# A change to a kernel

A Trainium2 kernel in raw Bass. Each change is traced through the code before it is run; then its result is given, and at the end why.

## The inputs

From the reference program:

~~~python
D_MODEL = 1024
BATCH = 1
SEQ = 256
DEPTH = 2
F32 = jnp.float32
EPS = 1e-6
MEM_LEN = 256
MAX_POS_OFFSET = 1024
SSM_WIDTH = 512
SSM_GROUP = 16
SSM_GROUPS = SSM_WIDTH // SSM_GROUP
SSM_STATE = 64
DT_MIN = 1e-3
DT_MAX = 1e-1
ATT_HEAD_DIM = 64
ATT_SLOTS = 4
DIL_PAIRS = ((128, 1), (512, 4), (2048, 16))
N_DIL = len(DIL_PAIRS)
ATT_HEADS = ATT_SLOTS * N_DIL
ATT_WIDTH = ATT_HEADS * ATT_HEAD_DIM
ATT_OUT = ATT_SLOTS * ATT_HEAD_DIM
BLOCK = 128
ROPE_THETA = 10000.0
X_HEADS = 4
X_HEAD_DIM = 128
X_WIDTH = X_HEADS * X_HEAD_DIM
N_BRANCH = 3
IN_COLS = SSM_WIDTH + 3 * ATT_WIDTH + X_WIDTH + N_BRANCH * D_MODEL
D_FF = 2816
N_EXPERTS = 8
TOP_K = 2
D_FF_EXPERT = 3584
N_DENSE = (DEPTH + 1) // 2
N_MOE = DEPTH // 2
kernel_name = 'hybrid_s5_dilated_memory_moe_block'
~~~

The reference program's inputs, by name, type and shape:

~~~text
x: float32 [1, 256, 1024]
mem: float32 [1, 256, 1024]
positions: int32 [1, 256]
norm_mix: float32 [2, 1024]
w_in: float32 [2, 1024, 6400]
ssm_a_re: float32 [2, 32, 64]
ssm_a_im: float32 [2, 32, 64]
ssm_log_dt: float32 [2, 32]
ssm_b_re: float32 [2, 32, 64, 16]
ssm_b_im: float32 [2, 32, 64, 16]
ssm_c_re: float32 [2, 32, 16, 64]
ssm_c_im: float32 [2, 32, 16, 64]
ssm_d: float32 [2, 512]
ssm_w_glu: float32 [2, 512, 1024]
w_ssm_out: float32 [2, 512, 1024]
att_q_norm: float32 [2, 64]
att_k_norm: float32 [2, 64]
w_att_out: float32 [2, 256, 1024]
norm_mem: float32 [2, 1024]
w_mem_kv: float32 [2, 1024, 1024]
mem_q_norm: float32 [2, 128]
mem_k_norm: float32 [2, 128]
w_mem_out: float32 [2, 512, 1024]
w_o: float32 [2, 1024, 1024]
norm_ffn: float32 [2, 1024]
ffn_w_gate: float32 [1, 1024, 2816]
ffn_w_up: float32 [1, 1024, 2816]
ffn_w_down: float32 [1, 2816, 1024]
moe_w_router: float32 [1, 1024, 8]
moe_w_gate: float32 [1, 8, 1024, 3584]
moe_w_up: float32 [1, 8, 1024, 3584]
moe_w_down: float32 [1, 8, 3584, 1024]
~~~

## The kernel

This version passes the check below. Parts that the changes do not touch are left out, as marked.

~~~python
import math
from contextlib import ExitStack
import numpy as np
import concourse.bass as bass
from concourse import mybir
F32 = mybir.dt.float32
F32R = mybir.dt.float32r
I32 = mybir.dt.int32
ALU = mybir.AluOpType
ACT = mybir.ActivationFunctionType
AX = mybir.AxisListType
P = 128
BANK = 512
NEG = -1e30
EPS = 1e-6
TWO_PI = 2 * math.pi
# ... lines 17 to 21 left out
def decoder_trunk(nc, x_in, mem_in, positions, norm_mix, w_in, a_re, a_im, log_dt, b_re, b_im,
# ... lines 23 to 25 left out
    _, SEQ, D = x_in.shape
    MEM = mem_in.shape[1]
    L = norm_mix.shape[0]
    C = SEQ // P
    KD = D // P
    COLS = w_in.shape[2]
    GROUPS, STATE = a_re.shape[1:]
    GCH = b_re.shape[3]
    SSM = GROUPS * GCH
    KS = SSM // P
    NJ = GROUPS * STATE // P
# ... lines 37 to 42 left out
    AW = HEADS * HD
    XD = g_mq.shape[1]
    XW = w_mem_kv.shape[2] // 2
    XH = XW // XD
    Q0, K0, V0, MQ0, GATE0 = SSM, SSM + AW, SSM + 2 * AW, SSM + 3 * AW, SSM + 3 * AW + XW
    FF = ffn_gate.shape[2]
# ... lines 49 to 52 left out
    KT = TILE // BANK
# ... lines 54 to 58 left out
    NF = FF // 256
# ... lines 60 to 66 left out
    def sem(name):
        if name not in sems:
            sems[name] = ctx.enter_context(nc.semaphore(name))
        return sems[name]
    def buffers(stack):
        return lambda name, shape, dt=F32: stack.enter_context(nc.sbuf_tensor(name, shape, dt))
    with ctx:
        sb = buffers(ctx)
        ps = ctx.enter_context(nc.psum_tensor("ps", [P, 8, BANK], F32))
        def renamed(name, shape, dt):
            with ExitStack() as place:
                return place.enter_context(nc.sbuf_tensor(name, shape, dt))
# ... lines 79 to 83 left out
        hT = sb("hT", [P, KD, SEQ])
# ... lines 85 to 89 left out
        ident = sb("ident", [P, P])
        ones = sb("ones", [P, P])
        before = sb("before", [P, P])
# ... lines 93 to 103 left out
        half_pi = sb("half_pi", [P, 1])
# ... lines 105 to 124 left out
        bT = mb("bT", [P, NJ // 4, 2, P])
        gT_lo = renamed("gT_lo", [P, KS, SEQ], F32R)
        cT = mb("cT", [P, NJ, 2, 2 * GCH])
# ... lines 128 to 130 left out
        spT = mb("spT", [P, 8, NJ])
        dt16 = mb("dt16", [NJ, 2])
# ... lines 133 to 136 left out
        scale_mq = mb("scale_mq", [P, C, XH])
        stat = mb("stat", [P, 8, 4])
# ... lines 139 to 144 stand in the diff
        sb1 = buffers(first)
        invf = sb1("invf", [P, HD // 2])
# ... lines 147 to 150 left out
        first.close()
        late = ExitStack()
        lb = buffers(late)
        squares = ExitStack()
        t1 = buffers(squares)("t1", [P, 2, C, AW])
        t2 = buffers(squares)("t2", [P, 2, C, AW])
# ... lines 157 to 196 left out
        def spread(a, axis, n):
            a = a.unsqueeze(axis)
            shape = list(a.shape)
# ... lines 200 to 206 left out
        TABLE_PIECES = ((0, 2), (2, NJ))
        def table(t, j0, j1):
            return t[:, j0:j1, :].rearrange("p j t -> p (j t)")
# ... lines 210 to 215 left out
        oT = (xT_hi[:, 0:2], xT_lo[:, 0:2])
        omem = z[:, :, MQ0:MQ0 + XW]
# ... lines 218 to 230 stand in the diff
            t = [blocks(w_mem_kv[l], KT * i, KT * i + KT, BANK * n, BANK * n + BANK)
                 for n in range(2) for i in range(2)]
# ... lines 233 to 248 left out
        def tile_uses():
            uses, col, mid = [], 0, 0
# ... lines 251 to 285 left out
        assert (SSM_COLS + 1) * BANK >= GATE0 and len(FILL) == UNITS + 2
        BATCHES = (("h", KD // 2), ("ssm", 1), ("b", 2), ("c", 2), ("u", KS // 2), ("qk", HEADS // 2), ("mem_qk", XH),
                   ("att_out", 1), ("mem_out", XH // 2), ("merged", KD // 2), ("ffn", KD // 2))
# ... lines 289 to 295 stand in the diff
        params = sem("params_loaded")
        lrates = [sem(f"layer_rates_loaded{l}") for l in range(L)]
        lparams = [sem(f"layer_params_loaded{l}") for l in range(L)]
        N_SMALL = 7
        BASE = [0, MIX_TILES + FFN_TILES]
        ctx.enter_context(nc.allow_non_contiguous_dma(reason="gains and skips by channel: small"))
# ... lines 302 to 317 stand in the diff
            def load(n, src, shift=0, blocks_=None, cols_=slice(None)):
                if n >= R:
# ... lines 320 to 325 left out
                v = ring[:, n % R, :].rearrange("p (k n) -> p k n", k=blocks_ or src.shape[1])
                sp.dma_start(v[:, :, cols_], src).then_inc(full[n % R], 16)
# ... lines 328 to 378 left out
            def moe_src(e, f, i):
                w = (moe_gate, moe_gate, moe_up, moe_up)[i]
                src = w[0].rearrange("e k n -> (e k) n")[
                    bass.ds(e * D + (i % 2) * KT * P, KT * P), bass.ds(f * BANK, BANK)]
                return src.rearrange("(k p) n -> p k n", p=P)
            def moe_down_src(e, f, i):
                src = moe_down[0].rearrange("e k n -> (e k) n")[
# ... lines 386 to 417 left out
        def _(pool):
            built = sem("pool_chain")
            n = [0]
            def chain(ins):
                n[0] += 1
                ins.then_inc(built, 1)
# ... lines 424 to 442 left out
            def rsqrt_mean(dst, src, count, of, done, eps=EPS):
                pool.wait_ge(*of)
                chain(nc.gpsimd.tensor_scalar(src, src, 1.0 / count, eps, ALU.mult, ALU.add))
                nc.gpsimd.tensor_tensor(dst, src, half_neg[:, 0:src.shape[1]], ALU.pow).then_inc(done, 1)
# ... lines 447 to 454 stand in the diff
                        for g in range(NG):
# ... lines 456 to 458 left out
                for v in range(NJ // 2):
                    w = wv[v % 2]
                    pool.wait_ge(sem("states_turned"), NJ // 2 * l + v + 1)
# ... lines 462 to 466 left out
                           (sem("mk_squared"), l + 1), sem("mk_rs"))
# ... lines 468 to 473 stand in the diff
            used = [0]
            def batch(ins, wait=None):
                if wait:
                    pe.wait_ge(*wait)
                if tr[0] >= 4:
                    pe.wait_ge(sem("transposed_used"), tr[0] - 3)
                col = 0
                for a in ins:
                    o = ps[0:a.shape[1], 4 + tr[0] % 4, col:col + a.shape[0]]
                    last = nc.tensor.transpose(o, a, ident[0:a.shape[0], 0:a.shape[0]])
                    col += a.shape[0]
                tr[0] += 1
                last.then_inc(sem("transposed"), 1)
# ... lines 487 to 501 left out
            def part(n, i, tiles, lhs, k_tile, width=BANK, between=None):
                pair = 2 * (acc[0] % 2)
                if acc[0] >= 2 and i == 0:
                    pe.wait_ge(sem("columns_used"), acc[0] - 1)
                split = len(lhs) == 2
                if split:
                    w_hi, w_lo = split_weights(n + i, width)
                else:
                    w = tile(n + i, width)
                for c in range(C):
                    for k in range(k_tile):
                        kk = i * k_tile + k
                        o, t = ps[:, pair + c, 0:width], slice(c * P, (c + 1) * P)
                        first, end = kk == 0, kk == tiles * k_tile - 1
                        if split:
                            last = split_product(o, lhs[0][:, kk, t], lhs[1][:, kk, t], w_hi[:, k, :], w_lo[:, k, :],
                                                 first, end)
                        else:
                            last = nc.tensor.matmul(o, lhs[0][:, kk, t], w[:, k, :], start=first, stop=end,
                                                    skip_group_check=True)
                    if c == 0 and between is not None:
                        between()
                if i < tiles - 1:
                    last.then_inc(sem("middle_tiles_used"), 1)
                else:
                    acc[0] += 1
                    last.then_inc(sem("columns_done"), 1)
            def columns(n, tiles, lhs, k_tile, width=BANK):
                for i in range(tiles):
                    part(n, i, tiles, lhs, k_tile, width)
# ... lines 532 to 544 left out
            def block_pairs(src, k0, k1, wait):
                for k in range(k0, k1, 2):
                    batch([src[:, c, (k + i) * P:(k + i + 1) * P] for i in range(2) for c in range(C)], wait)
            def mixer(l):
                n = BASE[l]
                if l == 0:
                    pe.wait_ge(sem("ident_ready"), 1)
                    pe.wait_ge(sem("mem_loaded"), 16)
                    for k in range(0, KD, 2):
                        batch([h[:, c, (k + i) * P:(k + i + 1) * P] for i in range(2) for c in range(C)])
                        if k == 0:
                            pe.wait_ge(sem("par_loaded"), 16 * 6)
                            nc.tensor.transpose(ps[:, 0, 0:NPAR], par_rows[:], ident[0:NPAR, 0:NPAR]).then_inc(
# ... lines 558 to 564 stand in the diff
                    else:
                        pe.wait_ge(sem("memT_scaled"), 1)
                    part(n, i, 2, memory, KT)
                block_pairs(x, 0, KD, (sem("x_loaded"), 16) if l == 0 else (sem("x_ready"), 1))
                part(n + 2, 0, 2, memory, KT)
                if l == 0:
                    coefficients()
                part(n + 2, 1, 2, memory, KT)
# ... lines 573 to 585 stand in the diff
                part(n + 2, 0, 2, (hT,), KT)
                pe.wait_ge(sem("transposed_used"), tr[0])
                def rotated_input(v):
                    if v > 0:
                        pe.wait_ge(sem("bu_used"), NJ // 2 * l + v)
                    for i in range(2):
                        j = 2 * v + i
                        o = 32 * (j % 4)
                        for r in range(2):
                            last = nc.tensor.matmul(ps[:, 4 + i, r * SEQ:(r + 1) * SEQ], bT[o:o + 32, j // 4, r, :],
                                                    uT[o:o + 32, j // 4, :], start=True, stop=True)
                    last.then_inc(sem("bu_done"), 1)
                def state_output(v):
                    pe.wait_ge(sem("states_ready"), NJ // 2 * l + v + 1)
# ... lines 600 to 617 left out
                def head_blocks(src, o, count, wait):
                    for i in range(0, count, 2):
                        batch([src[:, c, o + (i + d) * P:o + (i + d + 1) * P] for d in range(2) for c in range(C)], wait)
# ... lines 621 to 626 left out
                def scores(u):
# ... lines 628 to 635 left out
                    for g in range(NG):
                        hd = g * SLOTS + s
                        o = HD * (hd % 2)
                        bank, col = 4 + g * nk // BANK, g * nk % BANK
# ... lines 640 to 664 left out
                for s in range(UNITS + 2):
# ... lines 666 to 678 left out
                    if s < len(FILL):
# ... lines 680 to 684 left out
                        elif t == "transposes":
# ... lines 686 to 688 left out
                            for q in range(KS):
                                for c in range(C):
                                    col = (q % 2 * C + c) * P
# ... lines 692 to 724 left out
                part(n + 4, 0, 1, omT, KS, between=lambda: block_pairs(merged, 0, KT, (sem("merged_ready"), 2 * l + 1)))
                n += 5
                pe.wait_ge(sem("transposed_used"), batches_to(l, "mem_out") + 2)
# ... lines 728 to 730 left out
                pe.wait_ge(sem("transposed_used"), batches_to(l, "merged"))
                out_half_part(n, 1, 0)
                out_half_part(n, 1, 1, between=lambda: block_pairs(x, 0, KT, (sem("x_half_ready"), l + 1)))
# ... lines 734 to 738 left out
            def dense():
# ... lines 740 to 770 left out
                def step(f, shift, between=None):
# ... lines 772 to 774 left out
                    down(f, 4, shift, False, False, between)
                pe.wait_ge(sem("transposed_used"), batches_to(0, "ffn") - 2)
                hidden(0, 0, between=lambda: block_pairs(x, KT, KD, (sem("x_mixed"), 1)))
                pe.wait_ge(sem("transposed_used"), batches_to(0, "ffn"))
                hidden(1, 1)
                hidden(2, 0, bank=2)
# ... lines 781 to 787 stand in the diff
            def experts():
                pe.wait_ge(sem("router_loaded"), 16)
                for half in range(2):
                    if half == 1:
                        block_pairs(x, KT, KD, (sem("x_mixed"), 2))
                    pe.wait_ge(sem("transposed_used"), batches_to(1, "ffn") - 2 + 2 * half)
                    if half == 0:
                        pe.wait_ge(sem("columns_used"), COL_TILES * L - 1)
                    for c in range(C):
                        for k in range(half * KT, (half + 1) * KT):
                            last = nc.tensor.matmul(ps[:, LOGIT_BANKS[c], 0:NE], hT[:, k, c * P:(c + 1) * P],
# ... lines 799 to 905 left out
        def _(act):
            emptied = [0]
            cols = [0]
            def from_batch(moves):
                act.wait_ge(sem("transposed"), emptied[0] + 1)
                for dst, src, scale in moves(ps[:, 4 + emptied[0] % 4, :]):
                    last = nc.scalar.activation(dst, src, ACT.Copy, scale=scale)
                emptied[0] += 1
                last.then_inc(sem("transposed_used"), 1)
            def pairs(dst, q, gain=None):
                def moves(b):
                    if gain is None:
                        return [(dst[:, q:q + 2, :], b.rearrange("p (k t) -> p k t", k=2), 1.0)]
                    return [(dst[:, q + i, :], b[:, i * SEQ:(i + 1) * SEQ], gain(q + i)) for i in range(2)]
                return moves
            split_tiles = [0]
            def weights_high(l, count=1):
                for _ in range(count):
# ... lines 924 to 930 left out
                    nc.scalar.activation(hi_m[:, m % 2, :], ring[:, n % R, :], ACT.Copy).then_inc(
                        sem("mixer_hi_ready"), 1)
            def take_columns(dst):
                act.wait_ge(sem("columns_done"), cols[0] + 1)
                pair = 2 * (cols[0] % 2)
                for c in range(C):
                    last = nc.scalar.activation(dst[:, c, :], ps[:, pair + c, 0:dst.shape[2]], ACT.Copy,
                                                scale=rs[:, 2 + c:3 + c])
                cols[0] += 1
                last.then_inc(sem("columns_used"), 1)
            def sum_squares(slot, src, done, junk=h):
                for c in range(C):
# ... lines 943 to 952 stand in the diff
                    act.wait_ge(sem("par_ready"), 1)
                    for q in range(0, KD, 2):
# ... lines 955 to 958 left out
                        for i in range(2):
                            last = nc.scalar.activation(xT_hi[:, q + i, :], b[:, i * SEQ:(i + 1) * SEQ], ACT.Copy,
                                                        scale=gains[:, 1, 0, q + i:q + i + 1])
# ... lines 962 to 964 left out
                    for q in range(0, KD, 2):
                        act.wait_ge(sem("memT_low"), q // 2 + 1)
                        nc.scalar.activation(memT[:, q:q + 2, :], ps[:, 4 + q // 2 % 4, :].rearrange(
                            "p (k t) -> p k t", k=2), ACT.Copy).then_inc(sem("transposed_used"), 1)
                    act.wait_ge(lrates[l], 16 * 3)
                    nc.scalar.activation(dt16[:], dt16[:], ACT.Exp).then_inc(sem("dt_ready"), 1)
# ... lines 971 to 979 left out
                def input_transposed():
# ... lines 981 to 994 stand in the diff
                    nc.scalar.activation(rope[:, 0], turns[:], ACT.Sin, scale=-1.0,
# ... lines 996 to 1003 stand in the diff
                    for c in range(C):
                        last = nc.scalar.activation(kv[:, c, half * BANK:(half + 1) * BANK],
# ... lines 1006 to 1032 stand in the diff
                    for c in range(C):
                        for hd in range(heads):
                            last = nc.scalar.activation(scrap(c, hd), src[:, c, o + hd * dim:o + (hd + 1) * dim],
                                                        ACT.Square, accum_out=sums(c, hd))
                    return last
                for n in range(2, SSM_COLS + 1):
                    if n == SSM_COLS:
# ... lines 1040 to 1042 left out
                        nc.scalar.activation(flat(gT_hi), flat(gT), ACT.Copy).then_inc(sem("gT_hi_ready"), 1)
# ... lines 1044 to 1051 left out
                        nc.scalar.activation(flat(xT_hi), flat(hT), ACT.Copy).then_inc(sem("input_hi_ready"), 1)
# ... lines 1053 to 1076 left out
                for s in range(UNITS + 2):
                    if 1 <= s <= UNITS:
                        w = (4 if s > ATT_UNITS else NG * ((s - 1) // SLOTS + 1)) * P
                        act.wait_ge(sem("slot_done"), (UNITS + 2) * l + s + 1)
                        nc.scalar.activation(pT[:, 0:w], flat_banks(6, 2)[:, 0:w], ACT.Copy).then_inc(
                            sem("probsT_ready"), 1)
                    if s < ATT_UNITS:
                        w = NG * (s // SLOTS + 1) * P
                        act.wait_ge(sem("max_ready"), UNITS * l + s + 1)
                        nc.scalar.activation(pr[:, s % 2, 0:w], sc[:, s % 2, 0:w], ACT.Exp, scale=-1.0,
                                             bias=stat[:, s, 0:1], accum_out=stat[:, s, 1:2]).then_inc(
                                                 sem("probs_ready"), 1)
                    elif s < UNITS:
                        c, hd = (s - ATT_UNITS) // 2, (s - ATT_UNITS) % 2 * 2
                        act.wait_ge(sem("max_ready"), UNITS * l + s + 1)
                        for i in range(2):
                            last = nc.scalar.activation(
                                pr[:, s % 2, i * MEM:(i + 1) * MEM], ps[:, 4, i * MEM:(i + 1) * MEM], ACT.Exp,
                                scale=scale_mq[:, c, hd + i:hd + i + 1], bias=rm[:, 0, c, hd + i:hd + i + 1],
# ... lines 1096 to 1099 left out
                    if s < len(FILL):
# ... lines 1101 to 1113 left out
                        elif t == "transposes":
                            act.wait_ge(sem("columns_done"), cols[0] + 1)
                            pair = 2 * (cols[0] % 2)
                            nc.scalar.activation(flat(soT_hi), flat_banks(pair, 2), ACT.Copy).then_inc(
# ... lines 1118 to 1129 left out
                def operand_high(dst, q):
                    act.wait_ge(sem("transposed"), emptied[0] + 1)
                    b = ps[:, 4 + emptied[0] % 4, :]
                    nc.scalar.activation(dst[:, q:q + 2, :], b.rearrange("p (k t) -> p k t", k=2),
                                         ACT.Copy).then_inc(sem("xT_hi_ready"), 1)
# ... lines 1135 to 1149 left out
            def hi_part(src, src_full, m, shift, after=True, up=None):
# ... lines 1151 to 1155 left out
                nc.scalar.activation(hi[:, m % H, :], src, ACT.Copy).then_inc(sem("hi_ready"), 1)
            def dense():
# ... lines 1158 to 1161 left out
                for half in range(2):
                    act.wait_ge(sem("columns_done"), COL_TILES - 1 + half)
                    split(half, 0, False, 1)
                    for q in range(half * KT, (half + 1) * KT, 2):
                        act.wait_ge(sem("transposed"), emptied[0] + 1)
                        b = ps[:, 4 + emptied[0] % 4, :]
                        for i in range(2):
                            last = nc.scalar.activation(hT_hi[:, q + i, :], b[:, i * SEQ:(i + 1) * SEQ], ACT.Copy,
                                                        scale=gains[:, 2, 0, q + i:q + i + 1])
# ... lines 1171 to 1176 stand in the diff
                    for c in range(C):
                        o = slice(c * 256, (c + 1) * 256)
                        last = nc.scalar.activation(gate_act[:, o], ps[:, bank + c, 0:256], ACT.Silu,
                                                    scale=rs[:, 2 + c:3 + c])
                    last.then_inc(sem("silu_done"), 1)
                def act_hi(f, dst=aT_hi, bank=2):
                    act.wait_ge(sem("actT_done"), f)
                    nc.scalar.activation(dst[:, 0:BANK], ps[:, bank, :], ACT.Copy).then_inc(sem("aT_hi_ready"), 1)
# ... lines 1185 to 1193 left out
                split(2, 0, False, 1)
                act.wait_ge(sem("x_rs"), 2)
# ... lines 1196 to 1205 stand in the diff
                split(FFN_TILES - 2, 0)
                act.wait_ge(sem("act_ready"), NF - 1)
                silu(3 * NF - 2)
                split(FFN_TILES - 1, 0)
                act_hi(NF, end_hi)
# ... lines 1211 to 1213 left out
            def experts():
# ... lines 1215 to 1231 left out
                def gathered_high(count, half):
                    k = slice(half * KT, (half + 1) * KT)
                    act.wait_ge(sem("xe_scaled"), 2 * count - 1 + half)
                    nc.scalar.activation(xe_hi[:, k], xe[:, k], ACT.Copy).then_inc(sem("xe_hi_ready"), 1)
                def expert(e, gathers, last_one):
# ... lines 1237 to 1244 left out
                    def act_hi(a, down_done, dst=aT_hi):
                        act.wait_ge(sem("actT_done"), a)
                        act.wait_ge(sem("split_used"), down_done)
                        nc.scalar.activation(dst[:, 0:BANK], ps[:, 2, :], ACT.Copy).then_inc(sem("aT_hi_ready"), 1)
# ... lines 1249 to 1293 left out
        def _(dve):
# ... lines 1295 to 1310 left out
            def weights_low(l, count=1):
                for _ in range(count):
                    m = split_tiles[0]
                    split_tiles[0] += 1
                    n = BASE[l] + SPLIT[m - l * len(SPLIT)]
                    dve.wait_ge(sem("mixer_hi_ready"), m + 1)
                    V.tensor_tensor(ring_lo[:, n % R, :], ring[:, n % R, :], hi_m[:, m % 2, :].bitcast(F32),
                                    ALU.subtract).then_inc(sem("mixer_lo_ready"), 1)
            operands = [0]
            def operand_low(dst, k0, k1, batch):
                for q in range(k0, k1, 2):
# ... lines 1322 to 1324 left out
                    V.tensor_tensor(dst[1][:, q:q + 2, :], b.rearrange("p (k t) -> p k t", k=2),
                                    dst[0][:, q:q + 2, :].bitcast(F32), ALU.subtract).then_inc(
# ... lines 1327 to 1349 left out
            def constants():
                dve.wait_ge(sem("consts_ready"), 1)
                V.tensor_copy(ramp[:], ramp_i[:])
                for c in range(C):
                    for i, g in enumerate((1, 2)):
# ... lines 1355 to 1357 left out
            def rotary_angles():
                dve.wait_ge(sem("pos_loaded"), 16)
                chain(V.tensor_copy(pos[:], pos_i[:]))
                for c in range(C):
                    last = V.tensor_scalar(turns[:, c, :], invf[:], pos[:, c:c + 1], None, ALU.mult)
# ... lines 1363 to 1373 stand in the diff
                for i in range(2):
# ... lines 1375 to 1389 stand in the diff
                chain(V.tensor_scalar(s[:, 5, :], s[:, 5, :], 1.0, None, ALU.subtract))
# ... lines 1391 to 1398 left out
                chain(V.tensor_tensor(s[:, 0, :], s[:, 0, :], s[:, 1, :], ALU.add))
# ... lines 1400 to 1412 stand in the diff
                    for g in range(2):
                        rows = slice(g * STATE, (g + 1) * STATE)
                        last = V.tensor_tensor(b_bar[rows, r, :, g * GCH:(g + 1) * GCH], b_tmp[rows], b_tmp2[rows], op)
# ... lines 1416 to 1442 stand in the diff
                    if v < 2:
                        dve.wait_ge(sem("rotation_ready"), 2 * l + v + 1)
                    cos, sin = costab[:, j:j + 2, :], sintab[:, j:j + 2, :]
                    bu = ps[:, 4:6, :].rearrange("p j (r t) -> p j r t", r=2)
                    dve.wait_ge(sem("bu_done"), NJ // 2 * l + v + 1)
# ... lines 1448 to 1450 left out
                    dve.wait_ge(sem("bu_used"), NJ // 2 * l + v + 1)
                    w = wv[v % 2]
                    if v >= 2:
                        dve.wait_ge(sem("y_done"), NJ // 2 * l + v - 1)
                    V.tensor_tensor(w[:, :, 0, :], wa[:, :, 0, :], wb[:, :, 1, :], ALU.add)
                    chain(V.tensor_tensor(w[:, :, 1, :], wa[:, :, 1, :], wb[:, :, 0, :], ALU.subtract))
                    if v > 0:
                        dve.wait_ge(sem("states_ready"), NJ // 2 * l + v)
# ... lines 1459 to 1468 left out
            def skip_path(l, q):
                dve.wait_ge(sem("y_done"), NJ // 2 * l + 2 * q + 2)
# ... lines 1471 to 1475 left out
            def attention_inputs(l):
                if l == 0:
                    dve.wait_ge(sem("rope_ready"), 1)
# ... lines 1479 to 1574 left out
            def gated(b, half):
# ... lines 1576 to 1578 left out
                dst = merged[:, :, half * BANK:(half + 1) * BANK] if b == 0 else g
# ... lines 1580 to 1635 left out
            def dense():
# ... lines 1637 to 1671 left out
                step(1, 0, True)
                dve.wait_ge(sem("memory_hi_ready"), 1)
# ... lines 1674 to 1681 stand in the diff
                split(FFN_TILES - 1, 0)
                act_low(NF, end_hi, end_lo)
                weights_low(1, 2)
# ... lines 1685 to 1688 left out
                last.then_inc(sem("x_ready"), 1)
                dve.wait_ge(sem("x_ready"), 1)
# ... lines 1691 to 1847 left out
def kernel(**inputs):
# ... lines 1849 to 1858 left out
    shape = inputs["x"].shape
# ... lines 1860 to 1863 left out
~~~

## The check

Each version is built for the chip and then run in the instruction-level simulator with its race detector on. The run must end, and the outputs must be finite and agree with the reference within bounds. A version can fail by a data race, a semaphore race, a deadlock, NaN or inf, wrong values, a read of memory that it has not written, or a refusal by the build. The simulator fills memory that was never written with NaN and refuses most reads of bytes that still belong to an earlier tile. The race detector takes semaphore waits and drains, with what follows from them, as order. Queue order serves between TensorE's matmuls and transposes, except in the row-tile case below; on another engine it does not order a compute instruction's write after an earlier compute instruction's read, whatever the distance. It also counts as data races, when nothing orders them, two engines on one PSUM bank and 32-partition quadrant, reads included; two matmuls from different row tiles of one tiling mode into one bank and quadrant; and two Pool instructions in which different Q7 cores both read or both write the same 16 partitions, the cores being counted from each operand's start partition. A wait on an engine's compute instruction covers its earlier compute instructions. Most reads of SBUF or PSUM bytes last written under another tensor's name are refused, padding included.

## Change 1, to the kernel above

~~~diff
--- before.py
+++ after.py
@@ -139,6 +139,15 @@
         early = ExitStack()
         eb = buffers(early)
         costab = eb("costab", [P, NJ, SEQ])
+        ahead = ExitStack()
+        ab = buffers(ahead)
+        sp16_next = ab("sp16_next", [NJ, 12, P])
+        b_raw_next = ab("b_raw_next", [P, 2, NJ, GCH])
+        b_bar_next = ab("b_bar_next", [P, 2, NJ, 2 * GCH])
+        b_tmp_next = ab("b_tmp_next", [P, NJ, GCH])
+        b_tmp2_next = ab("b_tmp2_next", [P, NJ, GCH])
+        c_raw_next = ab("c_raw_next", [P, 2, 4, P])
+        ahead.close()
         sintab = eb("sintab", [P, NJ, SEQ])
         early.close()
         first = ExitStack()
@@ -218,13 +227,13 @@
         omT = (xT_hi[:, KT:KT + XH], xT_lo[:, KT:KT + XH])
         sig = z[:, :, K0:K0 + SSM]
         merged = h
-        b_raw = z[:, 1, GATE0:GATE0 + 2 * NJ * GCH].rearrange("p (r j c) -> p r j c", r=2, j=NJ)
-        b_bar = z[:, 1, GATE0 + 512:GATE0 + 512 + 2 * NJ * 2 * GCH].rearrange(
-            "p (r j c) -> p r j c", r=2, j=NJ)
-        b_tmp = z[:, 0, GATE0 + 1024:GATE0 + 1024 + NJ * GCH].rearrange("p (j c) -> p j c", j=NJ)
-        b_tmp2 = z[:, 0, GATE0 + 1280:GATE0 + 1280 + NJ * GCH].rearrange("p (j c) -> p j c", j=NJ)
-        sp16 = z[0:NJ, 0, GATE0 + 1536:GATE0 + 1536 + 12 * P].rearrange("j (i s) -> j i s", i=12)
-        c_raw = z[:, 0, GATE0:GATE0 + 2 * 4 * P].rearrange("p (r q s) -> p r q s", r=2, q=4)
+        b_raws = (z[:, 1, GATE0:GATE0 + 2 * NJ * GCH].rearrange("p (r j c) -> p r j c", r=2, j=NJ), b_raw_next[:])
+        b_bars = (z[:, 1, GATE0 + 512:GATE0 + 512 + 2 * NJ * 2 * GCH].rearrange(
+            "p (r j c) -> p r j c", r=2, j=NJ), b_bar_next[:])
+        b_tmps = (z[:, 0, GATE0 + 1024:GATE0 + 1024 + NJ * GCH].rearrange("p (j c) -> p j c", j=NJ), b_tmp_next[:])
+        b_tmps2 = (z[:, 0, GATE0 + 1280:GATE0 + 1280 + NJ * GCH].rearrange("p (j c) -> p j c", j=NJ), b_tmp2_next[:])
+        sp16s = (z[0:NJ, 0, GATE0 + 1536:GATE0 + 1536 + 12 * P].rearrange("j (i s) -> j i s", i=12), sp16_next[:])
+        c_raws = (z[:, 0, GATE0:GATE0 + 2 * 4 * P].rearrange("p (r q s) -> p r q s", r=2, q=4), c_raw_next[:])
         def blocks(w, k0, k1, n0, n1):
             return w[k0 * P:k1 * P, n0:n1].rearrange("(k p) n -> p k n", p=P)
         def mix_tiles(l):
@@ -289,7 +298,7 @@
         def batches_to(l, name):
             n = KD // 2 + l * sum(b for _, b in BATCHES)
             for key, b in BATCHES:
-                n += b
+                n += 0 if l > 0 and key in ("ssm", "b", "c") else b
                 if key == name:
                     return n
         full_e = [sem(f"expert_tile_arrived_{r}") for r in range(RM)]
@@ -302,16 +311,16 @@
         block = ctx.enter_context(nc.Block())
         def load_rates(queue, l):
             rates = lrates[l]
-            queue.dma_start(sp16[:, 0, :], a_re[l].rearrange("(j g) p -> j (g p)", g=2)).then_inc(rates, 16)
-            queue.dma_start(sp16[:, 1, :], a_im[l].rearrange("(j g) p -> j (g p)", g=2)).then_inc(rates, 16)
+            queue.dma_start(sp16s[l][:, 0, :], a_re[l].rearrange("(j g) p -> j (g p)", g=2)).then_inc(rates, 16)
+            queue.dma_start(sp16s[l][:, 1, :], a_im[l].rearrange("(j g) p -> j (g p)", g=2)).then_inc(rates, 16)
             queue.dma_start(dt16[:], log_dt[l].rearrange("(j g) -> j g", g=2)).then_inc(rates, 16)
         def load_matrices(queue, l):
             s = lparams[l]
             for r, w in enumerate((b_re, b_im)):
-                queue.dma_start(b_raw[:, r], w[l].rearrange("(j g) p c -> (g p) j c", g=2)).then_inc(s, 16)
+                queue.dma_start(b_raws[l][:, r], w[l].rearrange("(j g) p c -> (g p) j c", g=2)).then_inc(s, 16)
             for r, w in enumerate((c_re, c_im)):
                 for half in range(2):
-                    queue.dma_start(c_raw[:, r, :, half * STATE:(half + 1) * STATE],
+                    queue.dma_start(c_raws[l][:, r, :, half * STATE:(half + 1) * STATE],
                                    w[l].rearrange("(q g) c p -> (g c) q p", q=4)).then_inc(s, 16)
         @block.sync
         def _(sp):
@@ -447,8 +456,6 @@
             rsqrt_mean(rs[:, 0:C], ss[:, 0:C], D, (sem("mem_squared"), 1), sem("mem_rs"))
             for l in range(L):
                 rsqrt_mean(rs[:, 2:2 + C], ss[:, 2:2 + C], D, (sem("x_squared"), 2 * l + 1), sem("x_rs"))
-                if l > 0:
-                    load_matrices(nc.gpsimd, l)
                 if l == 0:
                     pool.wait_ge(sem("grid_ready"), 1)
                     for c in range(C):
@@ -468,6 +475,8 @@
                 rsqrt_mean(flat(scale_mq), rm[:, 0].rearrange("p c h -> p (c h)"), 1, (sem("mq_squared"), l + 1),
                            sem("mq_rs"), XD * EPS)
                 rsqrt_mean(rs[:, 2:2 + C], ss[:, 2:2 + C], D, (sem("x_squared"), 2 * l + 2), sem("x_rs"))
+                if l == 0:
+                    load_matrices(nc.gpsimd, 1)
         @block.tensor
         def _(pe):
             tr = [0]
@@ -558,7 +567,7 @@
                                 sem("par_transposed"), 1)
                     pe.wait_ge(sem("par_ready"), 1)
                 def coefficients():
-                    batch([sp16[:, i, :] for i in (6, 7, 10, 11, 2, 3)], (sem("ssm_params"), l + 1))
+                    batch([sp16s[0][:, i, :] for i in (6, 7, 10, 11, 2, 3)], (sem("ssm_params"), 1))
                 for i in range(2):
                     if l == 0:
                         pe.wait_ge(sem("memT_low"), 2 * i + 2)
@@ -573,13 +582,13 @@
                 n += KV_TILES
                 pe.wait_ge(sem("transposed_used"), batches_to(l, "h"))
                 n_in = n
-                part(n, 0, 2, (hT,), KT, between=None if l == 0 else coefficients)
-                part(n, 1, 2, (hT,), KT)
-                for r in range(2):
-                    batch([b_bar[:, r, 4 * q:4 * q + 4, :].rearrange("p j c -> p (j c)") for q in range(4)],
-                          (sem("b_bar_ready"), l + 1))
-                for r in range(2):
-                    batch([c_raw[:, r, q, :] for q in range(4)])
+                columns(n, 2, (hT,), KT)
+                if l == 0:
+                    for r in range(2):
+                        batch([b_bars[0][:, r, 4 * q:4 * q + 4, :].rearrange("p j c -> p (j c)") for q in range(4)],
+                              (sem("b_bar_ready"), 1))
+                    for r in range(2):
+                        batch([c_raws[0][:, r, q, :] for q in range(4)])
                 pe.wait_ge(sem("columns_used"), acc[0])
                 for q in range(0, KS, 2):
                     batch([z[:, c, (q + i) * P:(q + i + 1) * P] for i in range(2) for c in range(C)])
@@ -781,7 +790,26 @@
                 act_transposes(1, 0)
                 hidden(3, 1, bank=2)
                 down(1, 4, 0, True, False)
-                with pe.Fori(2, NF - 1) as f:
+                next_batches = [0]
+                def next_batch(ins, wait):
+                    pe.wait_ge(*wait)
+                    if next_batches[0]:
+                        pe.wait_ge(sem("next_batch_used"), next_batches[0])
+                    col = 0
+                    for a in ins:
+                        last = nc.tensor.transpose(ps[0:a.shape[1], 3, col:col + a.shape[0]], a,
+                                                   ident[0:a.shape[0], 0:a.shape[0]])
+                        col += a.shape[0]
+                    next_batches[0] += 1
+                    last.then_inc(sem("next_batch_done"), 1)
+                for f in range(2, NF - 1):
+                    if f in (3, 5):
+                        next_batch([c_raws[1][:, (f - 3) // 2, q, :] for q in range(4)], (lparams[1], 16 * 6))
+                    if f == 4:
+                        next_batch([sp16s[1][:, i, :] for i in (6, 7, 10, 11, 2, 3)], (sem("ssm_params"), 2))
+                    if f in (6, 7):
+                        next_batch([b_bars[1][:, f - 6, 4 * q:4 * q + 4, :].rearrange("p j c -> p (j c)")
+                                    for q in range(4)], (sem("b_bar_ready"), 2))
                     step(f, 3 * (f - 1))
                 step(NF - 1, 3 * (NF - 2), NF)
                 down(NF, FFN_TILES - 1, 0, False, True, lhs=(end_hi, end_lo))
@@ -943,10 +971,29 @@
                     last = nc.scalar.activation(junk[:, c, 0:D], src[:, c, :], ACT.Square,
                                                 accum_out=ss[:, slot + c:slot + c + 1])
                 last.then_inc(sem(done), 1)
+            def state_steps(l):
+                s = sp16s[l]
+                act.wait_ge(sem("angle_ready"), l + 1)
+                nc.scalar.activation(s[:, 6, :], s[:, 2, :], ACT.Exp)
+                nc.scalar.activation(s[:, 5, :], s[:, 9, :], ACT.Sin, scale=-1.0, bias=half_pi[0:NJ, :])
+                nc.scalar.activation(s[:, 8, :], s[:, 4, :], ACT.Sin).then_inc(sem("step_ready"), 1)
+            def coefficients_moves(b):
+                return [(spT[:, 0:6, :], b[:, 0:6 * NJ].rearrange("p (i j) -> p i j", i=6), 1.0)]
+            def input_matrix_moves(r, b):
+                return [(bT[:, :, r, :], b.rearrange("p (q s) -> p q s", q=4), 1.0)]
+            def output_matrix_moves(r, b):
+                v = b.rearrange("p (j g c) -> p j g c", g=2, c=GCH)
+                return [(cT[g * STATE:(g + 1) * STATE, :, r, g * GCH:(g + 1) * GCH],
+                         v[g * STATE:(g + 1) * STATE, :, g, :], 1.0 - 2.0 * r) for g in range(2)]
+            def tables(l):
+                for piece, (j0, j1) in enumerate(TABLE_PIECES):
+                    act.wait_ge(sem("phase_ready"), 2 * l + piece + 1)
+                    nc.scalar.activation(table(sintab, j0, j1), table(sintab, j0, j1), ACT.Sin, scale=TWO_PI)
+                    nc.scalar.activation(table(costab, j0, j1), table(costab, j0, j1), ACT.Sin, scale=-TWO_PI,
+                                         bias=half_pi[:]).then_inc(sem("rotation_ready"), 1)
             def mixer(l):
                 if l > 0:
                     act.wait_ge(sem("x_ready"), l)
-                    load_rates(nc.scalar, l)
                 if l == 0:
                     act.wait_ge(sem("par_transposed"), 1)
                     nc.scalar.activation(par[:], ps[:, 0, 0:NPAR], ACT.Copy).then_inc(sem("par_ready"), 1)
@@ -981,14 +1028,10 @@
                     for q in range(0, KD, 2):
                         from_batch(pairs(hT, q, lambda k: gains[:, 0, l, k:k + 1]))
                 if l > 0:
-                    act.wait_ge(lrates[l], 16 * 3)
-                    nc.scalar.activation(dt16[:], dt16[:], ACT.Exp).then_inc(sem("dt_ready"), 1)
                     weights_high(l)
                     input_transposed()
-                act.wait_ge(sem("angle_ready"), l + 1)
-                nc.scalar.activation(sp16[:, 6, :], sp16[:, 2, :], ACT.Exp)
-                nc.scalar.activation(sp16[:, 5, :], sp16[:, 9, :], ACT.Sin, scale=-1.0, bias=half_pi[0:NJ, :])
-                nc.scalar.activation(sp16[:, 8, :], sp16[:, 4, :], ACT.Sin).then_inc(sem("step_ready"), 1)
+                else:
+                    state_steps(l)
                 if l == 0:
                     act.wait_ge(sem("rope_angle_ready"), 1)
                     nc.scalar.activation(rope[:, 1], ang[:], ACT.Sin)
@@ -996,8 +1039,6 @@
                                          bias=half_pi[:]).then_inc(sem("rope_ready"), 1)
                     weights_high(l)
                     input_transposed()
-                def state_coefficients():
-                    from_batch(lambda b: [(spT[:, 0:6, :], b[:, 0:6 * NJ].rearrange("p (i j) -> p i j", i=6), 1.0)])
                 act.wait_ge(sem("mem_rs"), 1)
                 for half in range(2):
                     act.wait_ge(sem("columns_done"), cols[0] + 1)
@@ -1006,27 +1047,22 @@
                                                     ps[:, 2 * (cols[0] % 2) + c, :], ACT.Copy, scale=rs[:, c:c + 1])
                     cols[0] += 1
                     last.then_inc(sem("columns_used"), 1)
-                    if half == l:
-                        state_coefficients()
+                    if half == 0 and l == 0:
+                        from_batch(coefficients_moves)
+                if l > 0:
+                    tables(l)
                 act.wait_ge(sem("x_rs"), 2 * l + 1)
                 take_columns(z[:, :, 0:BANK])
-                for r in range(2):
-                    from_batch(lambda b: [(bT[:, :, r, :], b.rearrange("p (q s) -> p q s", q=4), 1.0)])
-                for r in range(2):
-                    def moves(b):
-                        v = b.rearrange("p (j g c) -> p j g c", g=2, c=GCH)
-                        return [(cT[g * STATE:(g + 1) * STATE, :, r, g * GCH:(g + 1) * GCH],
-                                 v[g * STATE:(g + 1) * STATE, :, g, :], 1.0 - 2.0 * r) for g in range(2)]
-                    if r == 0:
-                        act.wait_ge(sem("cT_zero"), l + 1)
-                    from_batch(moves)
+                if l == 0:
+                    for r in range(2):
+                        from_batch(lambda b: input_matrix_moves(r, b))
+                    act.wait_ge(sem("cT_zero"), 1)
+                    for r in range(2):
+                        from_batch(lambda b: output_matrix_moves(r, b))
                 for q in range(0, KS, 2):
                     from_batch(pairs(uT, q))
-                for piece, (j0, j1) in enumerate(TABLE_PIECES):
-                    act.wait_ge(sem("phase_ready"), 2 * l + piece + 1)
-                    nc.scalar.activation(table(sintab, j0, j1), table(sintab, j0, j1), ACT.Sin, scale=TWO_PI)
-                    nc.scalar.activation(table(costab, j0, j1), table(costab, j0, j1), ACT.Sin, scale=-TWO_PI,
-                                         bias=half_pi[:]).then_inc(sem("rotation_ready"), 1)
+                if l == 0:
+                    tables(l)
                 take_columns(z[:, :, BANK:2 * BANK])
                 def head_squares(src, o, dim, heads, sums, scrap):
                     act.wait_ge(sem("columns_used"), cols[0])
@@ -1171,6 +1207,7 @@
                         last.then_inc(sem("hT_hi_ready"), 1)
                         emptied[0] += 1
                 act.wait_ge(sem("x_mixed"), 1)
+                load_rates(nc.scalar, 1)
                 sum_squares(2, x, "x_squared")
                 def silu(gate_done, bank=0):
                     act.wait_ge(sem("split_used"), gate_done)
@@ -1196,10 +1233,28 @@
                 silu(2)
                 split(3, 0, pair=2)
                 step(1, 0, True)
+                act.wait_ge(lrates[1], 16 * 3)
+                nc.scalar.activation(dt16[:], dt16[:], ACT.Exp).then_inc(sem("dt_ready"), 1)
                 for k in range(KD):
                     last = nc.scalar.activation(xT_hi[:, k, :], memT[:, k, :], ACT.Copy, scale=gains[:, 1, 1, k:k + 1])
                 last.then_inc(sem("memory_hi_ready"), 1)
-                with act.Fori(2, NF - 1) as f:
+                next_batches = [0]
+                def from_next_batch(moves):
+                    next_batches[0] += 1
+                    act.wait_ge(sem("next_batch_done"), next_batches[0])
+                    for dst, src, scale in moves(ps[:, 3, :]):
+                        last = nc.scalar.activation(dst, src, ACT.Copy, scale=scale)
+                    last.then_inc(sem("next_batch_used"), 1)
+                for f in range(2, NF - 1):
+                    if f == 3:
+                        state_steps(1)
+                        act.wait_ge(sem("cT_zero"), 2)
+                    if f in (3, 5):
+                        from_next_batch(lambda b: output_matrix_moves((f - 3) // 2, b))
+                    if f == 4:
+                        from_next_batch(coefficients_moves)
+                    if f in (6, 7):
+                        from_next_batch(lambda b: input_matrix_moves(f - 6, b))
                     step(f, f - 1)
                 act.wait_ge(sem("split_used"), 3 * NF - 4)
                 act_hi(NF - 1)
@@ -1363,11 +1418,8 @@
                 chain(last)
                 chain(V.tensor_copy(ang[:], turns[:]))
                 reduce_angle(ang[:], turns[:], ang[:]).then_inc(sem("rope_angle_ready"), 1)
-            def ssm_setup(l):
-                s = sp16
-                if l > 0:
-                    dve.wait_ge(sem("x_ready"), l)
-                    weights_low(l)
+            def state_rates(l):
+                s = sp16s[l]
                 dve.wait_ge(lrates[l], 16 * 3)
                 dve.wait_ge(sem("dt_ready"), l + 1)
                 dt = spread(dt16[:], 2, STATE)
@@ -1375,15 +1427,12 @@
                     last = V.tensor_tensor(s[:, 2 + i, :].rearrange("j (g p) -> j g p", g=2),
                                            s[:, i, :].rearrange("j (g p) -> j g p", g=2), dt, ALU.mult)
                 chain(last)
-                if l > 0:
-                    weights_low(l)
                 reduce_angle(s[:, 4, :], s[:, 9, :], s[:, 3, :]).then_inc(sem("angle_ready"), 1)
                 chain(V.tensor_scalar(s[:, 10, :], s[:, 4, :], 1 / TWO_PI, None, ALU.mult))
                 chain(V.tensor_scalar(s[:, 11, :], s[:, 10, :], ROUND_FINE, None, ALU.add))
                 chain(V.tensor_scalar(s[:, 11, :], s[:, 11, :], ROUND_FINE, None, ALU.subtract))
-                if l == 0:
-                    rotary_angles()
-                    weights_low(l)
+            def state_coefficients(l):
+                s = sp16s[l]
                 dve.wait_ge(sem("step_ready"), l + 1)
                 V.tensor_tensor(s[:, 8, :], s[:, 8, :], s[:, 6, :], ALU.mult)
                 chain(V.tensor_tensor(s[:, 5, :], s[:, 5, :], s[:, 6, :], ALU.mult))
@@ -1400,13 +1449,17 @@
                 chain(V.reciprocal(s[:, 0, :], s[:, 0, :]))
                 V.tensor_tensor(s[:, 2, :], s[:, 2, :], s[:, 0, :], ALU.mult)
                 V.tensor_tensor(s[:, 3, :], s[:, 3, :], s[:, 0, :], ALU.mult).then_inc(sem("ssm_params"), 1)
+            def state_zeros(l):
+                V.memset(b_bars[l], 0.0)
+                V.memset(cT[:], 0.0).then_inc(sem("cT_zero"), 1)
+            def state_matrices(l):
                 if l == 0:
-                    weights_low(l)
-                V.memset(b_bar, 0.0)
-                V.memset(cT[:], 0.0).then_inc(sem("cT_zero"), 1)
-                dve.wait_ge(sem("transposed_used"), batches_to(l, "ssm"))
+                    dve.wait_ge(sem("transposed_used"), batches_to(l, "ssm"))
+                else:
+                    dve.wait_ge(sem("next_batch_used"), 2)
                 dve.wait_ge(lparams[l], 16 * 6)
                 f_re, f_im = spread(spT[:, 4, :], 2, GCH), spread(spT[:, 5, :], 2, GCH)
+                b_raw, b_bar, b_tmp, b_tmp2 = b_raws[l], b_bars[l], b_tmps[l], b_tmps2[l]
                 for r, (p, q, op) in enumerate(((f_re, f_im, ALU.subtract), (f_im, f_re, ALU.add))):
                     V.tensor_tensor(b_tmp, b_raw[:, 0], p, ALU.mult)
                     chain(V.tensor_tensor(b_tmp2, b_raw[:, 1], q, ALU.mult))
@@ -1416,27 +1469,46 @@
                     chain(last)
                 last = V.memset(stat[:, 0, 3:4], 0.0)
                 last.then_inc(sem("b_bar_ready"), 1)
-                if l == 0:
-                    dve.wait_ge(sem("rope_ready"), 1)
+            def table_turns():
                 for j in range(NJ):
                     last = V.tensor_scalar(costab[:, j, :], ramp[:], spT[:, 2, j:j + 1], ROUND, ALU.mult, ALU.add)
                 chain(last)
                 chain(V.tensor_scalar(flat(costab), flat(costab), ROUND, None, ALU.subtract))
+            def table_coarse():
                 for j in range(NJ):
                     last = V.scalar_tensor_tensor(out=sintab[:, j, :], in0=ramp[:], scalar=spT[:, 3, j:j + 1],
                                                   in1=costab[:, j, :], op0=ALU.mult, op1=ALU.subtract)
                 V.tensor_tensor(spT[:, 6, :], spT[:, 2, :], spT[:, 3, :], ALU.subtract)
                 chain(last)
                 chain(V.memset(stat[:, 0, 3:4], 0.0))
+            def table_fine():
                 for j in range(NJ):
                     last = V.scalar_tensor_tensor(out=sintab[:, j, :], in0=ramp[:], scalar=spT[:, 6, j:j + 1],
                                                   in1=sintab[:, j, :], op0=ALU.mult, op1=ALU.add)
                 chain(last)
+            def table_folds():
                 for j0, j1 in TABLE_PIECES:
                     s_ = table(sintab, j0, j1)
                     chain(V.tensor_scalar(s_, s_, 0.4999999, -0.4999999, ALU.min, ALU.max))
                     V.scalar_tensor_tensor(out=table(costab, j0, j1), in0=s_, scalar=-1.0, in1=s_,
                                            op0=ALU.mult, op1=ALU.max).then_inc(sem("phase_ready"), 1)
+            def ssm_setup(l):
+                if l > 0:
+                    dve.wait_ge(sem("x_ready"), l)
+                    weights_low(l, 2)
+                    return
+                state_rates(l)
+                rotary_angles()
+                weights_low(l)
+                state_coefficients(l)
+                weights_low(l)
+                state_zeros(l)
+                state_matrices(l)
+                dve.wait_ge(sem("rope_ready"), 1)
+                table_turns()
+                table_coarse()
+                table_fine()
+                table_folds()
             def ssm(l):
                 for v in range(NJ // 2):
                     j = 2 * v
@@ -1674,8 +1746,22 @@
                 for q in range(0, KD, 2):
                     last = memory_low(1, q)
                 last.then_inc(sem("memT_scaled"), 1)
-                with dve.Fori(2, NF - 1) as f:
+                state_rates(1)
+                for f in range(2, NF - 1):
                     step(f, f - 1)
+                    if f == 2:
+                        state_zeros(1)
+                        state_coefficients(1)
+                    elif f == 4:
+                        state_matrices(1)
+                    elif f == 5:
+                        table_turns()
+                    elif f == 6:
+                        table_coarse()
+                    elif f == 7:
+                        table_fine()
+                    elif f == 8:
+                        table_folds()
                 act_low(NF - 1)
                 split(FFN_TILES - 2, 0)
                 dense_product(NF, 3 * NF - 2)
~~~

### Trace

1. Hunks in diff order.
- Buffers: `sp16_next`, `b_raw_next`, `b_bar_next`, `b_tmp_next`, `b_tmp2_next` and `c_raw_next` are placed after `costab`. `ahead` closes, then `sintab` is placed.
- Views become per-layer pairs.
- `batches_to` drops ssm, b and c for l > 0.
- `load_rates` and `load_matrices` index by layer. Pool issues `load_matrices(…, 1)` after layer 0's second `x_rs`; ACT issues `load_rates` after `x_mixed`.
- PE: layer 1's setup batches leave `mixer` for `next_batch` in bank 3 (semaphores `next_batch_used`, `next_batch_done`), and Fori becomes a Python loop.
- ACT: helper functions; `state_steps(1)` and five bank-3 evacuations in `dense`.
- DVE: `ssm_setup` is cut into pieces; layer 1's `state_rates(1)` runs before the loop, its other pieces after `step(f)` for f = 2, 4, 5, 6, 7, 8.

2. Sizes. NJ = 32·64/128 = 16. Per partition, `sp16_next` is 12·128·4 = 6144 B, `b_raw_next` 2048, `b_bar_next` 4096, `b_tmp_next` 1024, `b_tmp2_next` 1024 and `c_raw_next` 4096, so 18432 B in all. `sintab` is 16·256·4 = 16384 B. `ahead.close()` precedes `sintab`, and `renamed` uses the same open-and-close idiom to share bytes, so `sintab` starts where `sp16_next` starts. `b_bar_next` lies at sintab bytes 8192 to 12288, which is j = 8 to 11. Its r = 1 half is bytes 10240 to 12288, j = 10 and 11. The last 2048 B of `c_raw_next` lie past `sintab`; their neighbours under `late` are left out.

3. Batch count. Layer 0 transposes all batches, so the base for l = 1 keeps the full sum. Layer 1 skips 1+2+2, and `n += 0 if l > 0 and key in ("ssm", "b", "c") else b` matches. PE and ACT both drop the same five. The counts agree.

4. Bank 3 handshake. PE order: f=3 c r0, f=4 coefficients, f=5 c r1, f=6 b r0, f=7 b r1. ACT has the same f for each. PE waits for `next_batch_used` ≥ 1, 2, 3, 4 before batches 2 to 5, and ACT waits for done 1 to 5. Widths are 4·128 = 512 columns, or 6·16 = 96. Is bank 3 otherwise busy? `hidden(2, 0, bank=2)` and `hidden(3, 1, bank=2)` fill banks 2 and 3 for the second block. Its silu and product feed the second transposes inside `step(2)`, ahead of f=3. Printed loop work uses bank 2 for the transposed activations. The bodies of `hidden` and `step` are left out, so bank 3 closes only as far as the print shows.

5. Do the new waits close a cycle? NF = 11, so f runs 2 to 9. DVE's `state_rates(1)` precedes its loop and waits for `dt_ready` 2, posted by ACT before its own loop. ACT f=3 waits for `angle_ready` 2 (given), then `cT_zero` 2, which DVE posts after `step(2)`. DVE's `state_coefficients(1)` waits for `step_ready` 2, which ACT posts before that `cT_zero` wait. PE f=4 waits for `ssm_params` 2 from there. DVE f=4 waits for `next_batch_used` 2, posted by ACT at the start of f=4. PE f=6 waits for `b_bar_ready` 2, posted after DVE's `step(4)`. Each wait points backward, so no cycle shows.

6. Moved writes. `load_rates(nc.scalar, 1)` refills `dt16` after `x_mixed`, long after layer 0's multiply. `act.wait_ge(lrates[1], 16 * 3)` guards the Exp. `spT` is refilled at f=4 after layer 0's mixer. DVE's coefficient reads use `spT` after `next_batch_used` ≥ 2. `cT` is cleared before `cT_zero` 2, and ACT fills it only after that. These hold.

7. Bytes under two names in the loop. Writer: `table_coarse()` at DVE f=6 executes `V.scalar_tensor_tensor(out=sintab[:, j, :], …)` for j = 0 to 15. Earlier users of those bytes:
- `sp16_next`: PE batch 2. DVE's f=4 wait on `next_batch_used` 2 covers it.
- `c_raw_next` r0 (bytes 14336 to 16384 of the region): batch 1, covered likewise.
- `b_bar_next` r0: PE batch 4, before PE `step(6)`.
- `b_bar_next` r1: PE batch 5, before PE `step(7)`.

8. Does anything in DVE's `step(6)` wait for batch 5? The step body is left out, but the printed ends fix its reach. After the loop DVE does `act_low(NF - 1)`, `split(FFN_TILES - 2, 0)`, `dense_product(NF, 3 * NF - 2)`. Hence `step(f)` carries `act_low(f)`, the split of tile 3f+1, `dense_product` for block f+1 with count 3f+1, and the splits of tiles 3f+2 and 3f+3. For f=6: product of block 7, count 19, splits up to tile 21. PE uses tiles 17, 18 and 19 in `step(6)`, and tiles 20 to 22 in `step(7)`, after batch 5. Count 19 is reached inside PE `step(6)`, which does cover batch 4. With `m % H` rotation and H of 2 or more, split 21 needs at most tile 19 released, still before batch 5. No such wait implies batch 5.

9. Does an indirect path exist? ACT consumes batch 5 at the head of its f=7, before its `step(7)`. DVE depends on that only in DVE `step(7)`, and `table_coarse` comes before it. PE's batch 5 waits for `b_bar_ready` 2 (after DVE `step(4)`) and `next_batch_used` 4, neither tied to `table_coarse`. The `chain` waits concern DVE's own results. So PE's read of `b_bar_next[:, 1]` and DVE's write of `sintab[:, 10:12, :]` have no order in either direction. The Trainium skill's overview says the engines run in parallel and synchronise only through semaphores, and that unsynced access to the same memory is a hazard.

10. Could the shared bytes be harmless? Both accesses cover all 128 partitions, and bytes 10240 to 12288 belong to both. If the write came first, the transpose would read table values; the missing order exists on every schedule.

11. Other rewrites. `table_turns` at f=5 writes `costab`, which lies before the new buffers. `table_fine` and `table_folds` follow DVE `step(7)`, whose product needs ACT's `step(7)`, beyond batch 5. Whether the left-out `late` buffers overlap `costab` or the new buffers rests on lines left out.

12. Weighing. The semaphore counts agree and no cycle is visible. The fault that the printed lines establish is the early reuse: `table_coarse()` at f=6 overwrites `b_bar_next`'s second half while PE reads it at f=7, with no wait between them. The forecast is a data race.

Verdict before the run: it fails with a data race (chance of passing: 10 in 100).

### Result

The version failed with a data race.

~~~text
RaceCondition: Single-core race (core 0)
WRITE(sintab) without proper synchronization with prior op READ(b_bar_next) which is PE instruction #1638, but this WRITE is only synchronized with PE instructions through #1613.
Prior Instruction I-2786 :  PE Matmult wait:S[next_batch_used]>=4 out=[dt.float32@ps_set+1536:[[4096, 128], [1, 128]]] in=[dt.float32@ident_set:[[128, 128], [1, 128]], dt.float32@b_bar_next_set+512:[[1024, 128], [1, 128]]] start_tensor_calc=True stop_tensor_calc=True is_transpose=True tile_size=(128, 128) tile_position=(0, 0) 
Current Instruction I-8386 : DVE TensorScalarPtr out=[dt.float32@sintab_set+2560:[[4096, 128], [1, 256]]] in=[dt.float32@ramp_set:[[256, 128], [1, 256]], dt.float32@spT_set+58:[[128, 128], [1, 1]], dt.float32@costab_set+2560:[[4096, 128], [1, 256]]] op0=AluOpType.mult reverse0=False op1=AluOpType.subtract reverse1=False apply_transpose=False is_tensor_scalar_addr=False is_scalar_tensor_tensor=True is_tensor_tensor_scan=False negate_second_output=False 
~~~

## Trying a fix

Step 9 found this fault. The READ is batch 5's `b_bar_next` at +512 (r = 1, q = 0), PE #1638; the WRITE is DVE's `sintab` at +2560 (j = 10) in `table_coarse()`, ordered through PE #1613 only. A wait for `next_batch_done` ≥ 5 supplies the order.

~~~diff
--- before.py
+++ after.py
@@ -1758,4 +1758,5 @@
                         table_turns()
                     elif f == 6:
+                        dve.wait_ge(sem("next_batch_done"), 5)
                         table_coarse()
                     elif f == 7:
~~~

The fifth increment sits on batch 5's last transpose, so the wait covers all PE reads of the new buffers. Batch 5 needs `b_bar_ready` 2, `next_batch_used` 4 and PE's `step(6)`; DVE has finished its own `step(6)` by then, so a deadlock is unlikely. No space or count changes. The risk is a second fault later: layer 1's five missing batches shift its PSUM banks, and left-out readers or `late` buffers may disagree. Chance of passing: 73 in 100.

The patched version passed the check.

The pass confirms that `dve.wait_ge(sem("next_batch_done"), 5)` alone cures the reported race, with no second fault in the simulator; the patched version was not run on a chip. The feared bank shift and `late` overlap brought no failure there. The patch gives up an overlap: DVE cannot start `table_coarse()` until PE has finished `step(6)` and batch 5. The printed lines show no other fault to mend.

## Why change 1 failed

Where bytes are given to two names, a compute engine's first write under the new name must be ordered after the last use of those bytes by any other engine under the old one, by a wait, a drain or what follows from them. The message reports that this order is missing here; the Trainium skill's overview adds that engines synchronise only through semaphores and that unsynced access is a hazard. Before the change, `b_bar` was a view of `z`, apart from `sintab`, so the tables could be built without regard to its transposes. On a chip, a DVE far enough ahead would feed table values into `bT`; not run.

The trace in hindsight. The forecast was right, and for the reported cause. Steps 2, 7 and 9 decided it and hold: they place the r = 1 half at j = 10 and 11 and find no order between "PE's read of `b_bar_next[:, 1]`" and the DVE write. Step 8 rests on left-out `step` bodies; the message settles its outcome, since the write's order with PE stops short of the read. The patched version settles the doubts about bank 3 in step 4, the waits in step 5 and the `late` buffers in step 11 for the simulator only, as it keeps those parts.

To carry over. When scratch buffers share bytes with a tensor written later, locate the last use of each shared piece on every engine and find what orders the first write to that piece after it.
